# A change to a kernel

A Trainium2 kernel in raw Bass for eight cores. Each change is traced through the code before it is run; then its result is given, and at the end why.

## The inputs

From the reference program:

~~~python
D_MODEL = 1024
BATCH = 1
SEQ = 512
DEPTH = 1
SSD_EXPAND = 2
SSD_D_INNER = SSD_EXPAND * D_MODEL
SSD_HEAD_DIM = 64
SSD_HEADS = SSD_D_INNER // SSD_HEAD_DIM
SSD_GROUPS = 4
SSD_HEADS_PER_GROUP = SSD_HEADS // SSD_GROUPS
SSD_STATE = 128
SSD_CONV = 4
SSD_CHUNK = 128
SSD_BC = SSD_GROUPS * SSD_STATE
SSD_XBC = SSD_D_INNER + 2 * SSD_BC
SSD_IN = SSD_D_INNER + SSD_XBC + SSD_HEADS
SGU_WIDTH = D_MODEL
SGU_GROUPS = 8
SGU_GROUP_DIM = SGU_WIDTH // SGU_GROUPS
SGU_CHUNK = 128
SGU_IN = 2 * SGU_WIDTH
N_BRANCH = 2
GATE_IN = N_BRANCH * D_MODEL
IN_COLS = SSD_IN + SGU_IN + GATE_IN
MIX_WIDTH = SSD_D_INNER + SGU_WIDTH
D_FF = 2816
FFN_CONV = 3
NORM_EPS = 1e-6
LN_EPS = 1e-5
kernel_name = "hybrid_ssd_sgu_convffn_block"
~~~

The reference program's inputs, by name, type and shape, before any split over the cores:

~~~text
x: float32 [1, 512, 1024]
norm1_w: float32 [1, 1024]
w_in: float32 [1, 1024, 9248]
b_gate: float32 [1, 2048]
conv_a_w: float32 [1, 4, 3072]
conv_a_b: float32 [1, 3072]
dt_bias: float32 [1, 32]
a_log: float32 [1, 32]
d_skip: float32 [1, 32]
ssd_norm_w: float32 [1, 2048]
uv_b: float32 [1, 2048]
v_ln_w: float32 [1, 1024]
v_ln_b: float32 [1, 1024]
w_spatial: float32 [1, 8, 128, 128]
b_spatial: float32 [1, 8, 128]
w_branch: float32 [1, 3072, 1024]
w_out: float32 [1, 1024, 1024]
norm2_w: float32 [1, 1024]
w_up: float32 [1, 1024, 5632]
conv_f_w: float32 [1, 3, 5632]
conv_f_b: float32 [1, 5632]
w_down: float32 [1, 2816, 1024]
final_norm_w: float32 [1024]
~~~

## The kernel

This version passes the check below. Parts that the changes do not touch are left out, as marked.

~~~python
from contextlib import ExitStack
import numpy as np
import concourse.bass as bass
from concourse import mybir
F32 = mybir.dt.float32
F32R = mybir.dt.float32r
ALU = mybir.AluOpType
ACT = mybir.ActivationFunctionType
CORES = 8
P = 128
W = 512
D = 1024
S = 512
NT = S // P
KD = D // P
DI = 2048
NH, HD, NG = 32, 64, 4
HG = NH // NG
SG = 8
FF = 2816
KF = FF // P
CHUNK = 128
OWN = S // CORES
HALO = 2
ROWS = OWN + HALO
WIN = S - ROWS
CWIN = WIN - 4
VA, VB = S - P, S - P - 64
PT = NT - 1
WIN_AT = WIN - PT * P
NORM_EPS, LN_EPS = 1e-6, 1e-5
# ... lines 32 to 34 left out
C_CAW, C_CAB, C_N1, C_N2, C_SN, C_CFW, C_CFB = 0, 96, 120, 128, 136, 152, 284
NPAR = C_CFB + 44
U_B, U_C, U_X, U_Z = 0, 2, (4, 8, 12, 16), (6, 10, 14, 18)
U_V, U_U, U_GB, U_GA, U_PA, U_PB, U_WO, U_UP, U_DOWN = 20, 24, 28, 32, 36, 44, 48, 52, 74
FG = KF // 2
NU = U_DOWN + KF // 2
WARM_UP = 9
FIRST, SECOND = slice(0, 2 * W), slice(2 * W, 4 * W)
QUARTERS = slice(0, W), slice(W, 2 * W)
HALVED = NU - 2
POOL_SQUARES = 6
LOADS, HIGHS = 8, 4
NARROW = (["C"] + [f"z{j}" for j in range(NG)] + ["u0", "u1", "gb0", "gb1", "ga0", "ga1", "pa0", "pa1", "pb0", "pb1",
          "wo0", "wo1"] + [f"up{i}" for i in range(FG)])
ENDS = {"C": U_C + 1, "pa0": U_PA + 3, "pa1": U_PA + 7, "wo0": U_WO + 2, "wo1": U_WO + 3, "up0": U_UP + 2,
# ... lines 50 to 54 left out
JOBS = (["dt", "dtt", "ct"] + [f"bt{t}" for t in range(PT)] + ["sums"] + [f"seg{c}" for c in range(8)] + ["cb"])
for _j in range(NG):
    JOBS += [f"xt{_j}{t}" for t in range(NT)] + (["yt2"] if _j == 3 else [])
    JOBS += [f"st{_j}", f"yd{_j}", f"off{_j}"] + ([f"yt{_j}"] if _j != 2 else [])
JOBS += ["mix0", "mix1", "yb0", "yb1", "m0", "m1", "h0", "h1"] + [f"ut{i}" for i in range(FG)]
J = {name: n for n, name in enumerate(JOBS)}
class Steps:
    def __init__(self, eng, sem):
        self.eng, self.sem, self.k = eng, sem, 0
    def mark(self, ins):
        ins.then_inc(self.sem, 1)
        self.k += 1
        return self.k
    def wait(self, value):
        self.eng.wait_ge(self.sem, value)
    def link(self, ins):
        self.wait(self.mark(ins))
def build_program(nc):
    def given(name, shape):
        return nc.dram_tensor(name, shape, F32, kind="ExternalInput").ap()
# ... lines 75 to 86 left out
    out = nc.dram_tensor("out", (OWN, D), F32, kind="ExternalOutput").ap()
    with ExitStack() as ctx:
        def sb(name, shape, dt=F32):
            return ctx.enter_context(nc.sbuf_tensor(name, shape, dt))
        def sem(name):
            return ctx.enter_context(nc.semaphore(name))
        with nc.sbuf_tensor("raw", [P, LOADS, 4 * W], F32) as raw:
# ... lines 94 to 96 left out
        t1h = sb("t1h", [P, KD * S], F32R)
        t1l = sb("t1l", [P, KD * S], F32R)
        ident = sb("ident", [P, P])
        upto = sb("upto", [P, P])
        after = sb("after", [P, P])
        after_r = sb("after_r", [P, P], F32R)
        adt_h, adt_l = sb("adt_h", [P, NH], F32R), sb("adt_l", [P, NH], F32R)
        ones = sb("ones", [P, P])
        pick = sb("pick", [16, 8], F32R)
        par = sb("par", [P, NPAR])
        valid = sb("valid_sb", [P, NT + 1])
# ... lines 108 to 116 left out
        rsy = sb("rsy", [P, 8])
# ... lines 118 to 126 left out
        with nc.sbuf_tensor("vboth", [P, KD, P], F32R) as vboth:
# ... lines 128 to 131 left out
        cpre = sb("cpre", [P, NG, ROWS])
        with (nc.sbuf_tensor("ybh", [P, KD, ROWS], F32R) as ybh, nc.sbuf_tensor("ybl", [P, KD, ROWS], F32R) as ybl):
# ... lines 134 to 141 left out
        stage = sb("stage", [P, 4, ROWS])
# ... lines 143 to 162 left out
        flat_xw = xw[:, :, :].rearrange("p a n -> p (a n)")
# ... lines 164 to 170 left out
        kr = lambda t, o, n: t[:, o:o + n * ROWS].rearrange("p (k r) -> p k r", k=n)
        fdn = flat_xs[:, 0:KF * OWN].rearrange("p (k r) -> p k r", k=KF)
        mh, ml = kr(t1h, 0, KD), kr(t1l, 0, KD)
        o2 = KD * ROWS
        nh, nl = kr(t1h, o2, KD), kr(t1l, o2, KD)
        hh = va[0:ROWS, 0:D]
        down, down_low = va[0:OWN, 0:D], vb
        xres = lambda c: (xwin, state)[c][0:ROWS, :]
        mm_cols = mm[:, :, :].rearrange("p h r -> p (h r)")
        spare = D + SG * ROWS
        fnw = lambda c: mm_cols[0:ROWS, 0:W] if c else seg[0:ROWS, spare:spare + W]
        ups = flat_xw[0:ROWS, 0:2 * W].rearrange("p (a n) -> p a n", a=2)
        cv = seg[:, 0:8 * OWN].rearrange("p (b f n) -> p b f n", b=2, f=4)
        taps_up = seg[:, 12 * OWN:20 * OWN].rearrange("p (b f n) -> p b f n", b=2, f=4)
        th = lambda k, a, b: t1h[:, k * S + a:k * S + b]
        tl = lambda k, a, b: t1l[:, k * S + a:k * S + b]
        loaded_unit = lambda u: raw[:, u % LOADS, :]
        unit = lambda u: wlo[:, u % LOADS, :]
        high = lambda u: whi[:, u % HIGHS, :]
        wide = ctx.enter_context(nc.psum_tensor("wide", [P, 4, W], F32))
        narrow = ctx.enter_context(nc.psum_tensor("narrow", [P, 2, W], F32))
        aux = ctx.enter_context(nc.psum_tensor("aux", [P, 2, W], F32))
        ssq_bank = narrow[:, 0, 0:2 * NT].rearrange("p (t i) -> p t i", i=2)
        rb_bank = narrow[:, 1, :]
        bank = lambda job: aux[:, J[job] % 2, :]
        nbank = lambda g: narrow[0:ROWS, NARROW.index(g) % 2, :]
        loaded = [sem(f"loaded{i}") for i in range(LOADS)]
        quarter_in, half_in = ([sem(f"{part}_in{i}") for i in range(2)] for part in ("quarter", "half"))
        quarter_hi, quarter_lo = sem("quarter_hi"), sem("quarter_lo")
        hi_ready, lo_ready = sem("hi_ready"), sem("lo_ready")
        units_done = sem("units_done")
        wide_free = [sem(f"wide_free{i}") for i in range(4)]
        narrow_free = [sem(f"narrow_free{i}") for i in range(2)]
        aux_ready = sem("aux_ready")
# ... lines 205 to 222 left out
        y_ready, y_sq, ya_hi, ya_lo = sem("y_ready"), sem("y_sq"), sem("ya_hi"), sem("ya_lo")
        sp_ready, v_ready, yb_ready, yb_hi = sem("sp_ready"), sem("v_ready"), sem("yb_ready"), sem("yb_hi")
        m_done, m_hi = sem("m_done"), sem("m_hi")
        h_sq, hn_hi, hn_lo, r2_ready = sem("h_sq"), sem("hn_hi"), sem("hn_lo"), sem("r2_ready")
        f_conv, f_silu, f_prod = sem("f_conv"), sem("f_silu"), sem("f_prod")
        both_ready, vb_low, vb_sum = sem("both_ready"), sem("vb_low"), sem("vb_sum")
        down_done, down_moved = sem("down_done"), sem("down_moved")
# ... lines 230 to 232 left out
        def wait_lo(eng, u):
            eng.wait_ge(lo_ready, u + 1)
        def wait_bank(eng, job):
            eng.wait_ge(aux_ready, J[job] + 1)
        def wait_end(eng, group):
            eng.wait_ge(units_done, ENDS[group] + 1)
        free_bank = lambda job: aux_free[J[job] % 2]
        free_narrow = lambda g: narrow_free[NARROW.index(g) % 2]
        def wait_freed(eng, job):
            eng.wait_ge(free_bank(job), J[job] // 2 + 1)
        def wait_taken(eng, group):
            eng.wait_ge(free_narrow(group), NARROW.index(group) // 2 + 1)
        per_head = lambda ap, n: ap.unsqueeze(2).to_broadcast([n, HG, HD])
        by_head = lambda ap: ap.rearrange("p (h d) -> p h d", h=HG)
        by_row = lambda ap: ap[:, 0:4 * ROWS].rearrange("p (f r) -> p f r", f=4)
        block = ctx.enter_context(nc.Block())
        @block.sync
        def _(sp_eng):
            sp_eng.dma_start(par[:, :], chan).then_inc(par_in, 16)
            for u in range(NU):
                if u >= LOADS:
                    sp_eng.wait_ge(units_done, u - LOADS + 1)
                if u == 0:
                    for i, part in enumerate(QUARTERS):
                        sp_eng.dma_start(loaded_unit(0)[:, part], units[0, :, part]).then_inc(quarter_in[i], 16)
                        if i == 0:
                            sp_eng.dma_start(xk(0), x_cols[:, 0, :]).then_inc(x_in[0], 16)
                    sp_eng.dma_start(wdt, w_dt).then_inc(wdt_in, 16)
                    sp_eng.dma_start(xk(1), x_cols[:, 1, :]).then_inc(x_in[1], 16)
                    sp_eng.dma_start(loaded_unit(0)[:, SECOND], units[0, :, SECOND]).then_inc(loaded[0], 16)
                    for k in range(2, KD):
                        sp_eng.dma_start(xk(k), x_cols[:, k, :]).then_inc(x_in[k], 16)
                elif u >= HALVED:
                    sp_eng.dma_start(loaded_unit(u)[:, FIRST], units[u, :, FIRST]).then_inc(half_in[u - HALVED], 16)
                    sp_eng.dma_start(loaded_unit(u)[:, SECOND], units[u, :, SECOND]).then_inc(loaded[u % LOADS], 16)
                else:
                    sp_eng.dma_start(loaded_unit(u), units[u]).then_inc(loaded[u % LOADS], 16)
                if u == 1:
                    sp_eng.dma_start(valid[:, :], valid_in).then_inc(small_in, 16)
                    sp_eng.dma_start(heads[:, :, :].rearrange("p a n -> p (a n)"),
                                     heads_in.rearrange("a n -> (a n)").partition_broadcast(P)).then_inc(small_in, 16)
                    for r in range(2):
                        sp_eng.dma_start(bias2[8 * r:8 * r + 8, :], bias_in).then_inc(small_in, 16)
                    sp_eng.dma_start(sbias[:, :], sb_in).then_inc(small_in, 16)
            for c in range(2):
                sp_eng.wait_ge(final[c], 1)
            sp_eng.dma_start(out, down).then_inc(stored, 16)
            sp_eng.wait_ge(stored, 16)
        @block.gpsimd
        def _(pool):
            G = nc.gpsimd
            st = Steps(pool, pool_steps)
            n_root = [0]
            def root(dst, src, n):
                n_root[0] += 1
                pool.wait_ge(msq_ready, n_root[0])
                G.tensor_tensor(dst, src, minus_half[0:n, 0:dst.shape[1]], ALU.pow).then_inc(rst_ready, 1)
# ... lines 290 to 346 left out
            def gated(j):
                wait_freed(pool, f"yd{j}")
                wait_taken(pool, f"z{j}")
                G.tensor_tensor(zs[:, j % 3, :], yt[:, :], zs[:, j % 3, :], ALU.mult).then_inc(y_ready, 1)
# ... lines 351 to 367 left out
            root(rsy[0:ROWS, 3:4], msy[0:ROWS, 3:4], ROWS)
            def product(i):
                pool.wait_ge(f_silu, i + 1)
                G.tensor_tensor(fdn[:, 2 * i:2 * i + 2, :], cv[:, i % 2, 0:2, :], cv[:, i % 2, 2:4, :],
                                ALU.mult).then_inc(f_prod, 1)
            for i in range(2, FG):
                if i == 2:
                    product(0)
                product(i - 1)
            product(FG - 1)
            root(rsy[0:OWN, 4:5], msy[0:OWN, 4:5], OWN)
        @block.scalar
        def _(act):
            A = nc.scalar.activation
            nxt = [0]
            def hi_to(last):
                while nxt[0] <= min(last, U_DOWN - 1):
                    u = nxt[0]
                    if u >= HIGHS:
                        act.wait_ge(units_done, u - HIGHS + 1)
                    act.wait_ge(loaded[u % LOADS], 16 * (u // LOADS + 1))
                    part = slice(0, 4 * W) if u else SECOND
                    A(high(u)[:, part], loaded_unit(u)[:, part], ACT.Copy).then_inc(hi_ready, 1)
                    nxt[0] += 1
            col = lambda c: par[:, c:c + 1]
            def first_taps(u_end, tile):
                for f in range(4):
                    act.wait_ge(units_done, u_end + 1)
                    A(xs[:, f, :], wide[:, f, :], ACT.Identity, bias=col(C_CAB + tile + f),
                      scale=col(C_CAW + 72 + tile + f)).then_inc(first_tap, 1)
            def silus(n):
                for f in range(4):
                    act.wait_ge(conv_ready, 4 * n + f + 1)
                    A(xs[:, f, :], xs[:, f, :], ACT.Silu).then_inc(silu_ready, 1)
            def square(k):
                A(sq(k), xk(k), ACT.Square).then_inc(squares, 1)
            act.wait_ge(consts, 8)
            A(warm[:, :], minus_half[:, 0:1], ACT.Copy)
            def quarter(i):
                act.wait_ge(quarter_in[i], 16)
                A(high(0)[:, QUARTERS[i]], loaded_unit(0)[:, QUARTERS[i]], ACT.Copy).then_inc(quarter_hi, 1)
            quarter(0)
            act.wait_ge(par_in, 16)
            for k in range(KD):
                act.wait_ge(x_in[k], 16)
                A(th(k, 0, S), xk(k), ACT.Copy, scale=col(C_N1 + k)).then_inc(t1_hi, 1)
                if k == 0:
                    quarter(1)
                    act.wait_ge(wdt_in, 16)
                    A(wdts[:, :, 0:NH], wdt, ACT.Copy).then_inc(wdt_hi, 1)
                elif k <= POOL_SQUARES:
                    if k == 1:
# ... lines 420 to 424 left out
            act.wait_ge(consts, 12)
            A(after_r[:, :], after[:, :], ACT.Copy).then_inc(after_rounded, 1)
            A(pick[:, :], picked, ACT.Copy).then_inc(bias_hi, 1)
            A(bias_h.bitcast(F32R), bias2, ACT.Copy).then_inc(bias_hi, 1)
# ... lines 429 to 462 left out
            def decays(first):
                for c in range(first, first + 4):
                    wait_bank(act, f"seg{c}")
                    A(seg[:, c * 4 * ROWS:(c + 1) * 4 * ROWS], bank(f"seg{c}")[:, 0:4 * ROWS],
                      ACT.Exp).then_inc(free_bank(f"seg{c}"), 1)
# ... lines 468 to 474 left out
            def z_rows(j):
                wait_end(act, f"z{j}")
                if j == 3:
                    act.wait_ge(y_sq, 1)
                A(zs[:, j % 3, :], nbank(f"z{j}"), ACT.Silu).then_inc(free_narrow(f"z{j}"), 1)
            def window_x(j):
                wait_bank(act, f"xt{j}{PT}")
                if j:
                    wait_bank(act, f"yd{j - 1}")
                A(xwin[:, :], bank(f"xt{j}{PT}"), ACT.Copy).then_inc(free_bank(f"xt{j}{PT}"), 1)
            def keep_state(j):
                wait_bank(act, f"st{j}")
                if j:
                    wait_bank(act, f"off{j - 1}")
                A(state[:, :], bank(f"st{j}"), ACT.Copy).then_inc(free_bank(f"st{j}"), 1)
            def y_split(j):
                wait_freed(act, f"yt{j}")
                A(yah[:, 4 * j:4 * j + 4, :], stage[:, :, :], ACT.Copy).then_inc(ya_hi, 1)
                act.wait_ge(y_ready, j + 1)
                A(zs[:, j % 3, :], zs[:, j % 3, :], ACT.Square, accum_out=ssq[0:ROWS, j:j + 1]).then_inc(y_sq, 1)
            def v_rows(c):
                cut = slice(c * W, (c + 1) * W)
                act.wait_ge(units_done, U_V + 2 * c + 2)
                A(vb[:, cut], wide[64:P, 2 * c + 1, :], ACT.Copy).then_inc(vb_low, 1)
                A(va[:, cut], wide[:, 2 * c, :], GELU).then_inc(wide_free[2 * c], 1)
            def v_second(c):
                cut = slice(c * W, (c + 1) * W)
                act.wait_ge(vb_sum, c + 1)
                A(vb[:, cut], vb[:, cut], GELU).then_inc(wide_free[2 * c + 1], 1)
            GELU = ACT.Gelu_apprx_tanh
# ... lines 505 to 545 left out
            def u_rows(c):
                wait_end(act, f"u{c}")
                A(uu[:, c * W:(c + 1) * W], nbank(f"u{c}"), GELU).then_inc(free_narrow(f"u{c}"), 1)
            def gate_rows(name, dst, c):
                wait_end(act, f"{name}{c}")
                A(dst[:, c * W:(c + 1) * W], nbank(f"{name}{c}"),
                  ACT.Sigmoid).then_inc(free_narrow(f"{name}{c}"), 1)
            hi_to(ENDS["u0"] + 3)
            u_rows(0)
# ... lines 555 to 564 left out
            gate_rows("ga", ga, 1)
            def split_bank(job, dst, done):
                wait_bank(act, job)
                A(dst, by_row(bank(job)), ACT.Copy).then_inc(done, 1)
            hi_to(U_PA + 7)
            for c in range(2):
                split_bank(f"yb{c}", ybh[:, 4 * c:4 * c + 4, :], yb_hi)
            hi_to(U_PB + 4)
            split_bank("m0", mh[:, 0:4, :], m_hi)
            hi_to(U_WO + 3)
            split_bank("m1", mh[:, 4:8, :], m_hi)
            def split_h(c, buf):
                wait_freed(act, f"h{c}")
                A(nh[:, 4 * c:4 * c + 4, :], buf[:, :, :], ACT.Copy).then_inc(hn_hi, 1)
                if c:
                    act.wait_ge(h_sq, 1)
                A(sink, hh[:, c * W:(c + 1) * W], ACT.Square, accum_out=ssq[0:ROWS, 8 + c:9 + c]).then_inc(h_sq, 1)
            hi_to(ENDS["wo0"] + 4)
            split_h(0, stage)
            hi_to(ENDS["wo1"] + 4)
            split_h(1, cpre)
            def up_rows(i):
                wait_end(act, f"up{i}")
                if i >= 2:
                    wait_bank(act, f"ut{i - 2}")
                A(ups[:, i % 2, :], nbank(f"up{i}"), ACT.Copy,
                  scale=rsy[0:ROWS, 5:6]).then_inc(free_narrow(f"up{i}"), 1)
            def silu_up(i):
                act.wait_ge(f_conv, i + 1)
                A(cv[:, i % 2, 0:2, :], cv[:, i % 2, 0:2, :], ACT.Silu).then_inc(f_silu, 1)
            hi_to(ENDS["up0"] + 2)
            act.wait_ge(r2_ready, 1)
            for i in range(FG):
                e = ENDS[f"up{i}"]
                hi_to(e + 2)
                up_rows(i)
                if i == 2:
                    silu_up(0)
                if i >= 2:
                    hi_to(e + 3)
                    silu_up(i - 1)
            hi_to(U_DOWN + 5)
            silu_up(FG - 1)
            hi_to(NU - 1)
            for c in range(2):
                act.wait_ge(down_done, c + 1)
                A(down_low[:, c * W:(c + 1) * W], wide[OWN:2 * OWN, c, :], ACT.Copy).then_inc(down_moved, 1)
            for c in range(2):
                act.wait_ge(out_sum, c + 1)
                act.wait_ge(h_sq, 2 + c)
                A(sink[0:OWN, :], down[:, c * W:(c + 1) * W], ACT.Square,
                  accum_out=ssq[0:OWN, 10 + c:11 + c]).then_inc(h_sq, 1)
            act.wait_ge(rst_ready, 5)
            act.wait_ge(weighted, 2)
            A(down[:, W:D], fnw(1)[0:OWN, :], ACT.Copy, scale=rsy[0:OWN, 4:5]).then_inc(final[1], 1)
        @block.vector
        def _(dve):
            V = nc.vector
            st = Steps(dve, dve_steps)
            nxt = [0]
            def lo_to(last):
                while nxt[0] <= min(last, U_DOWN - 1):
                    u = nxt[0]
                    part = slice(0, 4 * W) if u else SECOND
                    dve.wait_ge(hi_ready, u + 1)
                    V.tensor_tensor(unit(u)[:, part], loaded_unit(u)[:, part], high(u)[:, part].bitcast(F32),
                                    ALU.subtract).then_inc(lo_ready, 1)
                    nxt[0] += 1
            col = lambda c: par[:, c:c + 1]
            cols = lambda c, n: par[:, c:c + 4].unsqueeze(2).to_broadcast([P, 4, n])
            all_tiles = lambda ap: ap.unsqueeze(1).to_broadcast([P, NT, NH])
            def add_square(k):
                dve.wait_ge(*((squares, k + 1) if k < POOL_SQUARES else (pool_squares, k - POOL_SQUARES + 1)))
                if k > 1:
                    st.wait(k - 1)
                assert st.mark(V.tensor_tensor(sq(0), sq(0), sq(k), ALU.add)) == k
            def quarter(i):
                dve.wait_ge(quarter_hi, i + 1)
                part = QUARTERS[i]
                V.tensor_tensor(unit(0)[:, part], loaded_unit(0)[:, part], high(0)[:, part].bitcast(F32),
                                ALU.subtract).then_inc(quarter_lo, 1)
            quarter(0)
            dve.wait_ge(par_in, 16)
            for k in range(KD):
                dve.wait_ge(t1_hi, k + 1)
                V.scalar_tensor_tensor(tl(k, 0, S), xk(k), col(C_N1 + k), th(k, 0, S).bitcast(F32), ALU.mult,
                                       ALU.subtract).then_inc(t1_lo, 1)
                if k == 0:
                    quarter(1)
                    dve.wait_ge(wdt_hi, 1)
                    V.tensor_tensor(wdts[:, :, NH:2 * NH], wdt, wdts[:, :, 0:NH].bitcast(F32),
                                    ALU.subtract).then_inc(wdt_lo, 1)
                if k > 1:
                    if k == 2:
# ... lines 659 to 673 left out
            def normed_low(k):
                dve.wait_ge(t1_hi, KD + k + 1)
                V.tensor_tensor(tl(k, 0, S), xk(k), th(k, 0, S).bitcast(F32), ALU.subtract).then_inc(t1_lo, 1)
# ... lines 677 to 761 left out
            def turned_y(j):
                wait_bank(dve, f"yt{j}")
                if j:
                    dve.wait_ge(ya_lo, j)
                V.tensor_tensor(stage[:, :, :], by_row(bank(f"yt{j}")), cols(C_SN + 4 * j, ROWS),
                                ALU.mult).then_inc(free_bank(f"yt{j}"), 1)
            def turned_y_low(j):
                dve.wait_ge(ya_hi, j + 1)
                V.tensor_tensor(yal[:, 4 * j:4 * j + 4, :], stage[:, :, :], yah[:, 4 * j:4 * j + 4, :].bitcast(F32),
                                ALU.subtract).then_inc(ya_lo, 1)
            def weighted_x(j):
                if j:
                    wait_bank(dve, f"st{j - 1}")
                for t in range(PT):
                    wait_bank(dve, f"xt{j}{t}")
                    V.tensor_tensor(by_head(xw[:, t, :]), by_head(bank(f"xt{j}{t}")),
                                    per_head(wgt[:, t, j * HG:(j + 1) * HG], P),
                                    ALU.mult).then_inc(free_bank(f"xt{j}{t}"), 1)
            def scan(j):
                wait_bank(dve, f"off{j}")
                if j:
                    dve.wait_ge(y_ready, j)
                V.tensor_tensor(by_head(yt[:, :]), by_head(bank(f"off{j}")[0:ROWS, :]),
                                per_head(er[0:ROWS, PT, j * HG:(j + 1) * HG], ROWS),
                                ALU.mult).then_inc(free_bank(f"off{j}"), 1)
                wait_freed(dve, f"off{j}")
                V.tensor_tensor(yt[:, :], yt[:, :], bank(f"yd{j}")[0:ROWS, :], ALU.add).then_inc(free_bank(f"yd{j}"), 1)
# ... lines 789 to 809 left out
            def v_add(c):
                cut = slice(c * W, (c + 1) * W)
                dve.wait_ge(vb_low, c + 1)
                V.tensor_tensor(vb[:, cut], wide[0:64, 2 * c + 1, :], vb[:, cut], ALU.add).then_inc(vb_sum, 1)
# ... lines 814 to 849 left out
            def mean_square(dst, a, b, n):
                total = ssq[0:dst.shape[0], 15:16]
                st.link(V.tensor_tensor(total, a, b, ALU.add))
                V.tensor_scalar(dst, total, 1.0 / n, NORM_EPS, ALU.mult, ALU.add).then_inc(msq_ready, 1)
# ... lines 854 to 856 left out
            def low_bank(job, done, n, dst, top):
                dve.wait_ge(done, n)
                V.tensor_tensor(dst, by_row(bank(job)), top.bitcast(F32), ALU.subtract).then_inc(free_bank(job), 1)
            lo_to(U_PA + 3)
            for c in range(2):
                wait_bank(dve, f"mix{c}")
                V.tensor_tensor(yb[:, c * W:(c + 1) * W].rearrange("p (g d) -> p g d", g=4),
                                bank(f"mix{c}")[0:ROWS, :].rearrange("p (g d) -> p g d", g=4),
                                sbias[:, 4 * c:4 * c + 4].unsqueeze(2).to_broadcast([ROWS, 4, P]),
                                ALU.add).then_inc(free_bank(f"mix{c}"), 1)
            dve.wait_ge(rst_ready, 3)
            def branch_a(c):
                lo_to(ENDS[f"pa{c}"] + 1)
                wait_end(dve, f"pa{c}")
                wait_taken(dve, f"ga{c}")
                cut = slice(c * W, (c + 1) * W)
                V.scalar_tensor_tensor(mg[:, cut], nbank(f"pa{c}"), rsy[0:ROWS, 0:1], ga[:, cut], ALU.mult,
                                       ALU.mult).then_inc(free_narrow(f"pa{c}"), 1)
            branch_a(0)
            lo_to(U_PA + 7)
# ... lines 877 to 879 left out
            for c in range(2):
# ... lines 881 to 883 left out
                wait_taken(dve, f"gb{c}")
                V.tensor_tensor(ptmp, nbank(f"pb{c}"), gb[:, cut], ALU.mult).then_inc(free_narrow(f"pb{c}"), 1)
                wait_taken(dve, f"pb{c}")
                wait_taken(dve, f"pa{c}")
# ... lines 888 to 895 left out
            def residual(c):
                wait_end(dve, f"wo{c}")
                V.tensor_tensor(hh[:, c * W:(c + 1) * W], nbank(f"wo{c}"), xres(c),
                                ALU.add).then_inc(free_narrow(f"wo{c}"), 1)
            def turned_h(c, buf):
                wait_bank(dve, f"h{c}")
                V.tensor_tensor(buf[:, :, :], by_row(bank(f"h{c}")), cols(C_N2 + 4 * c, ROWS),
                                ALU.mult).then_inc(free_bank(f"h{c}"), 1)
            def turned_h_low(c, buf):
                dve.wait_ge(hn_hi, c + 1)
                V.tensor_tensor(nl[:, 4 * c:4 * c + 4, :], buf[:, :, :], nh[:, 4 * c:4 * c + 4, :].bitcast(F32),
                                ALU.subtract).then_inc(hn_lo, 1)
            lo_to(ENDS["wo0"] + 2)
            residual(0)
            turned_h(0, stage)
            turned_h_low(0, stage)
            residual(1)
            lo_to(ENDS["wo1"] + 2)
            turned_h(1, cpre)
            turned_h_low(1, cpre)
            dve.wait_ge(h_sq, 2)
            mean_square(msy[0:ROWS, 3:4], ssq[0:ROWS, 8:9], ssq[0:ROWS, 9:10], D)
            lo_to(U_UP + 2)
            dve.wait_ge(rst_ready, 4)
            V.tensor_tensor(rsy[0:ROWS, 5:6], rsy[0:ROWS, 3:4], valid[0:ROWS, NT:NT + 1], ALU.mult).then_inc(r2_ready, 1)
            def conv_up(i):
                wait_bank(dve, f"ut{i}")
                if i >= 2:
                    dve.wait_ge(f_prod, i - 1)
                halves = lambda ap: ap.rearrange("p (a f) n -> p a f n", a=2)
                per_channel = lambda c: (par[:, c:c + 2 * KF].rearrange("p (a k) -> p a k", a=2)[:, :, 2 * i:2 * i + 2]
                                         .unsqueeze(3).to_broadcast([P, 2, 2, OWN]))
                src, dst = halves(by_row(bank(f"ut{i}"))), halves(cv[:, i % 2, :, :])
                near, far = halves(taps_up[:, 0, :, :]), halves(taps_up[:, 1, :, :])
                tap = lambda n, to: V.tensor_tensor(to, src[:, :, :, n:n + OWN], per_channel(C_CFW + 44 * n), ALU.mult)
                if i:
                    dve.wait_ge(f_conv, i)
                own, one = st.mark(tap(2, dst)), st.mark(tap(1, near))
                tap(0, far).then_inc(free_bank(f"ut{i}"), 1)
                st.wait(own)
                own = st.mark(V.tensor_tensor(dst, dst, per_channel(C_CFB), ALU.add))
                wait_freed(dve, f"ut{i}")
                st.wait(one)
                st.link(V.tensor_tensor(near, near, far, ALU.add))
                st.wait(own)
                V.tensor_tensor(dst, dst, near, ALU.add).then_inc(f_conv, 1)
            for i in range(2, FG):
                if i == 2:
                    lo_to(ENDS["up1"] + 2)
                    conv_up(0)
                lo_to(ENDS[f"up{i}"] + 1)
                conv_up(i - 1)
            lo_to(U_DOWN + 3)
            conv_up(FG - 1)
            lo_to(NU - 1)
            dve.wait_ge(fnw_in, 32)
            for c in range(2):
                cut = slice(c * W, (c + 1) * W)
                dve.wait_ge(down_moved, c + 1)
                V.tensor_tensor(down[:, cut], wide[0:OWN, c, :], down_low[:, cut], ALU.add).then_inc(out_sum, 1)
            for c in range(2):
                dve.wait_ge(out_sum, c + 1)
                V.tensor_tensor(fnw(c)[0:OWN, :], down[:, c * W:(c + 1) * W], fnw(c)[0:OWN, :],
                                ALU.mult).then_inc(weighted, 1)
            dve.wait_ge(h_sq, 4)
            mean_square(msy[0:OWN, 4:5], ssq[0:OWN, 10:11], ssq[0:OWN, 11:12], D)
            dve.wait_ge(weighted, 1)
            dve.wait_ge(rst_ready, 5)
            V.tensor_scalar(down[:, 0:W], fnw(0)[0:OWN, :], rsy[0:OWN, 4:5], None, ALU.mult).then_inc(final[0], 1)
        @block.tensor
        def _(pe):
            MM = nc.tensor.matmul
            turn = nc.tensor.transpose
            n_job = [0]
            def job(name):
                n = n_job[0]
                assert JOBS[n] == name, (JOBS[n], name)
                if n >= 2:
                    pe.wait_ge(aux_free[n % 2], n // 2)
                n_job[0] += 1
                return aux[:, n % 2, :]
            def weights(u, kk, w0, w1, of):
                return of(u)[:, kk * W + w0:kk * W + w1]
            def by_channels(u, half, use, between=lambda kk: None):
                if u:
                    wait_lo(pe, u)
# ... lines 982 to 1014 left out
            def open_narrow(name):
                n = NARROW.index(name)
                if n >= 2:
                    pe.wait_ge(narrow_free[n % 2], n // 2)
            win_h = lambda half: lambda kk: th(4 * half + kk, WIN, S)
            win_l = lambda half: lambda kk: tl(4 * half + kk, WIN, S)
            def window(name, u, half, biased=None, between=lambda kk: None):
                if half == 0:
                    open_narrow(name)
                by_places(u, [(nbank(name), win_h(half), win_l(half))], half == 0, half == 1,
                          biased if half == 0 else None, between)
            part = lambda t, q: lambda kk: t[:, 4 * q + kk, :]
            def deep(name, u, q, n, ah, al, between=lambda kk: None):
                if q == 0:
                    open_narrow(name)
                by_places(u, [(nbank(name), part(ah, q), part(al, q))], q == 0, q == n - 1, None, between)
# ... lines 1031 to 1035 left out
                def between(kk):
                    k = 4 * half + kk
                    if k == 0:
                        pe.wait_ge(wdt_lo, 1)
                    for i, a in enumerate((th, tl)):
                        ins = MM(b_dt[0:2 * NH, :], wdts[:, k, :], a(k, 0, S), start=k == 0 and i == 0,
                                 stop=k == KD - 1 and i == 1)
                    ins.then_inc(slice_used if k < KD - 1 else aux_ready, 1)
                    if k == 3:
                        pe.wait_ge(dve_steps, KD - 1)
                        for t in range(NT):
                            ins = MM(ssq_bank[:, t, :], sq(0)[:, t * P:(t + 1) * P], ones[:, 0:2], start=True,
                                     stop=True)
                        ins.then_inc(ssq_ready, 1)
                    if k == 4:
                        pe.wait_ge(diag_ready, NT)
                        MM(rb_bank, ones[:, :], diag[:, :], start=True, stop=True).then_inc(rb_ready, 1)
# ... lines 1053 to 1065 left out
            def c_places(kk):
                if kk == 3:
                    b = job("ct")
                    wait_taken(pe, "C")
                    for f in range(4):
                        ins = turn(b[:, f * (S - CWIN):(f + 1) * (S - CWIN)], crow[:, f * P:(f + 1) * P],
                                   ident[0:S - CWIN, 0:S - CWIN])
                    ins.then_inc(aux_ready, 1)
            def b_places(t):
                if t == PT:
                    return
                if t == 0:
                    pe.wait_ge(silu_ready, 4)
                b = job(f"bt{t}")
                for g in range(NG):
                    ins = turn(b[:, g * P:(g + 1) * P], xs[:, g, t * P:(t + 1) * P], ident[:, :])
                ins.then_inc(aux_ready, 1)
# ... lines 1083 to 1092 left out
            def segments(c):
                b = job(f"seg{c}")
                pe.wait_ge(after_rounded, 1)
                pe.wait_ge(vseg_ready, 2 * c + 2)
                for part in (yah, yal):
                    ins = MM(b[:, 0:4 * ROWS], after_r[:, :], vseg(part, c).rearrange("p a r -> p (a r)"),
                             start=part is yah, stop=part is yal)
                ins.then_inc(aux_ready, 1)
            window("z0", U_Z[0], 0)
            window("z0", U_Z[0] + 1, 1, None, segments)
            def places(j):
                def between(t):
                    if t == 0:
                        pe.wait_ge(silu_ready, 4 * (j + 2))
                    b = job(f"xt{j}{t}")
                    for f in range(4):
                        ins = turn(b[:, f * P:(f + 1) * P], xs[:, f, t * P:(t + 1) * P], ident[:, :])
                    ins.then_inc(aux_ready, 1)
                return between
# ... lines 1112 to 1127 left out
            def from_state(j):
                b = job(f"off{j}")
                wait_freed(pe, f"st{j}")
                MM(b[0:ROWS, :], cwin[:, j, :], state[:, :], start=True, stop=True).then_inc(aux_ready, 1)
            def turn_rows(name, src, c, ready, n):
                b = job(name)
                pe.wait_ge(ready, n)
                for f in range(4):
                    ins = turn(b[:, f * ROWS:(f + 1) * ROWS], src[0:ROWS, c * W + f * P:c * W + (f + 1) * P],
                               ident[0:ROWS, 0:ROWS])
                ins.then_inc(aux_ready, 1)
            def before(j):
                def between(kk):
                    if j == 1:
                        segments(4 + kk)
                        if kk == 3:
                            b = job("cb")
                            pe.wait_ge(cwin_ready, 1)
                            pe.wait_ge(bwin_ready, 1)
                            for g in range(NG):
                                ins = MM(b[:, g * ROWS:(g + 1) * ROWS], bwin[:, g, :], cwin[:, g, :], start=True, stop=True)
                            ins.then_inc(aux_ready, 1)
                    elif kk == 0:
                        from_state(j - 2)
                    elif kk == 3 and j < NG:
                        turn_rows(f"yt{j - 2}", zs[:, (j - 2) % 3, :], 0, y_ready, j - 1)
# ... lines 1154 to 1205 left out
            def mix():
                pe.wait_ge(sp_ready, 1)
                pe.wait_ge(v_ready, 2)
                for c in range(2):
                    b = job(f"mix{c}")
                    for g in range(4 * c, 4 * c + 4):
                        cut = b[0:ROWS, (g % 4) * P:(g % 4 + 1) * P]
                        MM(cut, sp[:, g, :], va[:, g * P:(g + 1) * P], start=True, stop=False)
                        ins = MM(cut, sp2[:, g, :], vb[:, g * P:(g + 1) * P], start=False, stop=True)
                    ins.then_inc(aux_ready, 1)
            pe.wait_ge(ya_lo, NG)
            for c in range(2):
# ... lines 1218 to 1224 left out
            for c in range(2):
                for q in range(2):
                    wait_freed(pe, f"yb{q}")
                    deep(f"pb{c}", U_PB + 2 * c + q, q, 2, ybh, ybl)
                    if (c, q) == (1, 0):
                        turn_rows("m0", mg, 0, m_done, 1)
            wait_freed(pe, "m0")
            deep("wo0", U_WO, 0, 2, mh, ml)
            turn_rows("m1", mg, 1, m_done, 2)
            deep("wo1", U_WO + 1, 0, 2, mh, ml)
            wait_freed(pe, "m1")
            deep("wo0", U_WO + 2, 1, 2, mh, ml)
            def turn_h(c):
                n = NARROW.index(f"wo{c}")
                return lambda kk: turn_rows(f"h{c}", hh, c, narrow_free[n % 2], n // 2 + 1) if kk == 1 else None
            deep("wo1", U_WO + 3, 1, 2, mh, ml, turn_h(0))
            pe.wait_ge(hn_lo, 1)
            deep("up0", U_UP, 0, 2, nh, nl, turn_h(1))
            deep("up1", U_UP + 1, 0, 2, nh, nl)
            pe.wait_ge(hn_lo, 2)
            deep("up0", U_UP + 2, 1, 2, nh, nl)
            deep("up1", U_UP + 3, 1, 2, nh, nl)
            def turn_up(i):
                turn_rows(f"ut{i}", ups[:, i % 2, :], 0, free_narrow(f"up{i}"), NARROW.index(f"up{i}") // 2 + 1)
            turn_up(0)
            for i in range(2, FG):
                deep(f"up{i}", U_UP + 2 * i, 0, 2, nh, nl)
                turn_up(i - 1)
                deep(f"up{i}", U_UP + 2 * i + 1, 1, 2, nh, nl)
            for d in range(KF // 2):
                u = U_DOWN + d
                last = d == KF // 2 - 1
# ... lines 1257 to 1259 left out
                if u < HALVED:
                    pe.wait_ge(loaded[u % LOADS], 16 * (u // LOADS + 1))
                pe.wait_ge(f_prod, d + 1)
                for c in range(2):
                    if u >= HALVED:
                        if c == 0:
                            pe.wait_ge(half_in[u - HALVED], 16)
                        else:
                            pe.wait_ge(loaded[u % LOADS], 16 * (u // LOADS + 1))
                    for kk in range(2):
                        ins = MM(wide[kk * OWN:(kk + 1) * OWN, c, :], fdn[:, 2 * d + kk, :],
# ... lines 1271 to 1275 left out
                        ins.then_inc(down_done, 1)
                if not last:
                    ins.then_inc(units_done, 1)
                if d == 0:
                    turn_up(FG - 1)
            assert n_job[0] == len(JOBS)
def lay_units(w_in, w_branch, w_out, w_up, w_down):
    units = np.empty((NU, P, 4, W), np.float32)
    def quad(u, w, k0, cols):
        units[u] = w[k0 * P:(k0 + 4) * P, cols].reshape(4, P, W).transpose(1, 0, 2)
    def group(u, w, c0, depth=2):
        for q in range(depth):
            quad(u + q, w, 4 * q, slice(c0, c0 + W))
    group(U_B, w_in, B0)
    group(U_C, w_in, C0)
    for j in range(NG):
        group(U_X[j], w_in, X0 + j * W)
        group(U_Z[j], w_in, Z0 + j * W)
    for c in range(2):
        for u, c0 in ((U_V, V0), (U_U, U0), (U_GB, GB0), (U_GA, GA0)):
            group(u + 2 * c, w_in, c0 + c * W)
        group(U_PB + 2 * c, w_branch[DI:], c * W)
        group(U_PA + 4 * c, w_branch[:DI], c * W, 4)
        for q in range(2):
            quad(U_WO + 2 * q + c, w_out, 4 * q, slice(c * W, (c + 1) * W))
    for i in range(FG):
        cols = np.r_[2 * i * P:(2 * i + 2) * P, FF + 2 * i * P:FF + (2 * i + 2) * P]
        for q in range(2):
            quad(U_UP + 2 * q + i if i < 2 else U_UP + 2 * i + q, w_up, 4 * q, cols)
    for d in range(KF // 2):
        units[U_DOWN + d] = w_down[2 * d * P:(2 * d + 2) * P].reshape(2, P, 2, W).transpose(1, 2, 0, 3).reshape(P, 4, W)
    return units.reshape(NU, P, 4 * W)
# ... lines 1308 to 1331 left out
        valid = np.zeros((P, NT + 1), np.float32)
# ... lines 1333 to 1355 left out
~~~

## The check

Each version is built for the chip and then run in the instruction-level simulator with its race detector on. The run must end, and the outputs must be finite and agree with the reference within bounds. A version can fail by a data race, a semaphore race, a deadlock, NaN or inf, wrong values, a read of memory that it has not written, or a refusal by the build. The simulator fills memory that was never written with NaN and refuses most reads of bytes that still belong to an earlier tile.

## Change 1, to the kernel above

~~~diff
--- before.py
+++ after.py
@@ -56,7 +56,7 @@
 for _j in range(NG):
     JOBS += [f"xt{_j}{t}" for t in range(NT)] + (["yt2"] if _j == 3 else [])
     JOBS += [f"st{_j}", f"yd{_j}", f"off{_j}"] + ([f"yt{_j}"] if _j != 2 else [])
-JOBS += ["mix0", "mix1", "yb0", "yb1", "m0", "m1", "h0", "h1"] + [f"ut{i}" for i in range(FG)]
+JOBS += ["mix0", "mix1", "yb0", "yb1", "m0", "m1", "h0", "h1", "rows2"]
 J = {name: n for n, name in enumerate(JOBS)}
 class Steps:
     def __init__(self, eng, sem):
@@ -171,15 +171,16 @@
         kr = lambda t, o, n: t[:, o:o + n * ROWS].rearrange("p (k r) -> p k r", k=n)
         fdn = flat_xs[:, 0:KF * OWN].rearrange("p (k r) -> p k r", k=KF)
         mh, ml = kr(t1h, 0, KD), kr(t1l, 0, KD)
-        o2 = KD * ROWS
-        nh, nl = kr(t1h, o2, KD), kr(t1l, o2, KD)
+        n2 = lambda k: (stage, cpre)[k // 4][:, k % 4, :]
         hh = va[0:ROWS, 0:D]
         down, down_low = va[0:OWN, 0:D], vb
         xres = lambda c: (xwin, state)[c][0:ROWS, :]
         mm_cols = mm[:, :, :].rearrange("p h r -> p (h r)")
         spare = D + SG * ROWS
         fnw = lambda c: mm_cols[0:ROWS, 0:W] if c else seg[0:ROWS, spare:spare + W]
-        ups = flat_xw[0:ROWS, 0:2 * W].rearrange("p (a n) -> p a n", a=2)
+        scaled = flat_xw[:, 0:2 * 4 * ROWS].rearrange("p (b f r) -> p b f r", b=2, f=4)
+        row_scale = flat_xw[:, 2 * 4 * ROWS:2 * 4 * ROWS + ROWS]
+        row_diag = flat_xw[0:ROWS, 2 * 4 * ROWS + ROWS:2 * 4 * ROWS + 2 * ROWS]
         cv = seg[:, 0:8 * OWN].rearrange("p (b f n) -> p b f n", b=2, f=4)
         taps_up = seg[:, 12 * OWN:20 * OWN].rearrange("p (b f n) -> p b f n", b=2, f=4)
         th = lambda k, a, b: t1h[:, k * S + a:k * S + b]
@@ -194,6 +195,7 @@
         rb_bank = narrow[:, 1, :]
         bank = lambda job: aux[:, J[job] % 2, :]
         nbank = lambda g: narrow[0:ROWS, NARROW.index(g) % 2, :]
+        up_bank = lambda i: narrow[:, NARROW.index(f"up{i}") % 2, :]
         loaded = [sem(f"loaded{i}") for i in range(LOADS)]
         quarter_in, half_in = ([sem(f"{part}_in{i}") for i in range(2)] for part in ("quarter", "half"))
         quarter_hi, quarter_lo = sem("quarter_hi"), sem("quarter_lo")
@@ -223,7 +225,7 @@
         y_ready, y_sq, ya_hi, ya_lo = sem("y_ready"), sem("y_sq"), sem("ya_hi"), sem("ya_lo")
         sp_ready, v_ready, yb_ready, yb_hi = sem("sp_ready"), sem("v_ready"), sem("yb_ready"), sem("yb_hi")
         m_done, m_hi = sem("m_done"), sem("m_hi")
-        h_sq, hn_hi, hn_lo, r2_ready = sem("h_sq"), sem("hn_hi"), sem("hn_lo"), sem("r2_ready")
+        h_sq, n2_ready, r2_ready, rows_ready = sem("h_sq"), sem("n2_ready"), sem("r2_ready"), sem("rows_ready")
         f_conv, f_silu, f_prod = sem("f_conv"), sem("f_silu"), sem("f_prod")
         both_ready, vb_low, vb_sum = sem("both_ready"), sem("vb_low"), sem("vb_sum")
         down_done, down_moved = sem("down_done"), sem("down_moved")
@@ -370,18 +372,15 @@
                 pool.wait_ge(f_silu, i + 1)
                 G.tensor_tensor(fdn[:, 2 * i:2 * i + 2, :], cv[:, i % 2, 0:2, :], cv[:, i % 2, 2:4, :],
                                 ALU.mult).then_inc(f_prod, 1)
-            for i in range(2, FG):
-                if i == 2:
-                    product(0)
-                product(i - 1)
-            product(FG - 1)
+            for i in range(FG):
+                product(i)
             root(rsy[0:OWN, 4:5], msy[0:OWN, 4:5], OWN)
         @block.scalar
         def _(act):
             A = nc.scalar.activation
             nxt = [0]
             def hi_to(last):
-                while nxt[0] <= min(last, U_DOWN - 1):
+                while nxt[0] <= min(last, U_UP - 1):
                     u = nxt[0]
                     if u >= HIGHS:
                         act.wait_ge(units_done, u - HIGHS + 1)
@@ -573,39 +572,20 @@
             split_bank("m0", mh[:, 0:4, :], m_hi)
             hi_to(U_WO + 3)
             split_bank("m1", mh[:, 4:8, :], m_hi)
-            def split_h(c, buf):
-                wait_freed(act, f"h{c}")
-                A(nh[:, 4 * c:4 * c + 4, :], buf[:, :, :], ACT.Copy).then_inc(hn_hi, 1)
+            def square_h(c):
+                act.wait_ge(narrow_free[NARROW.index(f"wo{c}") % 2], NARROW.index(f"wo{c}") // 2 + 1)
                 if c:
                     act.wait_ge(h_sq, 1)
                 A(sink, hh[:, c * W:(c + 1) * W], ACT.Square, accum_out=ssq[0:ROWS, 8 + c:9 + c]).then_inc(h_sq, 1)
-            hi_to(ENDS["wo0"] + 4)
-            split_h(0, stage)
-            hi_to(ENDS["wo1"] + 4)
-            split_h(1, cpre)
-            def up_rows(i):
-                wait_end(act, f"up{i}")
-                if i >= 2:
-                    wait_bank(act, f"ut{i - 2}")
-                A(ups[:, i % 2, :], nbank(f"up{i}"), ACT.Copy,
-                  scale=rsy[0:ROWS, 5:6]).then_inc(free_narrow(f"up{i}"), 1)
+            square_h(0)
+            square_h(1)
+            wait_bank(act, "rows2")
+            A(row_scale, bank("rows2")[:, 0:ROWS], ACT.Copy).then_inc(rows_ready, 1)
             def silu_up(i):
                 act.wait_ge(f_conv, i + 1)
                 A(cv[:, i % 2, 0:2, :], cv[:, i % 2, 0:2, :], ACT.Silu).then_inc(f_silu, 1)
-            hi_to(ENDS["up0"] + 2)
-            act.wait_ge(r2_ready, 1)
             for i in range(FG):
-                e = ENDS[f"up{i}"]
-                hi_to(e + 2)
-                up_rows(i)
-                if i == 2:
-                    silu_up(0)
-                if i >= 2:
-                    hi_to(e + 3)
-                    silu_up(i - 1)
-            hi_to(U_DOWN + 5)
-            silu_up(FG - 1)
-            hi_to(NU - 1)
+                silu_up(i)
             for c in range(2):
                 act.wait_ge(down_done, c + 1)
                 A(down_low[:, c * W:(c + 1) * W], wide[OWN:2 * OWN, c, :], ACT.Copy).then_inc(down_moved, 1)
@@ -623,7 +603,7 @@
             st = Steps(dve, dve_steps)
             nxt = [0]
             def lo_to(last):
-                while nxt[0] <= min(last, U_DOWN - 1):
+                while nxt[0] <= min(last, U_UP - 1):
                     u = nxt[0]
                     part = slice(0, 4 * W) if u else SECOND
                     dve.wait_ge(hi_ready, u + 1)
@@ -897,57 +877,48 @@
                 wait_end(dve, f"wo{c}")
                 V.tensor_tensor(hh[:, c * W:(c + 1) * W], nbank(f"wo{c}"), xres(c),
                                 ALU.add).then_inc(free_narrow(f"wo{c}"), 1)
-            def turned_h(c, buf):
+            def turned_h(c):
                 wait_bank(dve, f"h{c}")
-                V.tensor_tensor(buf[:, :, :], by_row(bank(f"h{c}")), cols(C_N2 + 4 * c, ROWS),
-                                ALU.mult).then_inc(free_bank(f"h{c}"), 1)
-            def turned_h_low(c, buf):
-                dve.wait_ge(hn_hi, c + 1)
-                V.tensor_tensor(nl[:, 4 * c:4 * c + 4, :], buf[:, :, :], nh[:, 4 * c:4 * c + 4, :].bitcast(F32),
-                                ALU.subtract).then_inc(hn_lo, 1)
-            lo_to(ENDS["wo0"] + 2)
+                V.tensor_tensor((stage, cpre)[c][:, :, :], by_row(bank(f"h{c}")), cols(C_N2 + 4 * c, ROWS),
+                                ALU.mult).then_inc(n2_ready, 1)
+            lo_to(U_UP - 1)
             residual(0)
-            turned_h(0, stage)
-            turned_h_low(0, stage)
+            turned_h(0)
             residual(1)
-            lo_to(ENDS["wo1"] + 2)
-            turned_h(1, cpre)
-            turned_h_low(1, cpre)
+            turned_h(1)
             dve.wait_ge(h_sq, 2)
             mean_square(msy[0:ROWS, 3:4], ssq[0:ROWS, 8:9], ssq[0:ROWS, 9:10], D)
-            lo_to(U_UP + 2)
             dve.wait_ge(rst_ready, 4)
-            V.tensor_tensor(rsy[0:ROWS, 5:6], rsy[0:ROWS, 3:4], valid[0:ROWS, NT:NT + 1], ALU.mult).then_inc(r2_ready, 1)
+            st.link(V.tensor_tensor(rsy[0:ROWS, 5:6], rsy[0:ROWS, 3:4], valid[0:ROWS, NT:NT + 1], ALU.mult))
+            V.tensor_scalar(row_diag, ident[0:ROWS, 0:ROWS], rsy[0:ROWS, 5:6], None, ALU.mult).then_inc(r2_ready, 1)
+            dve.wait_ge(rows_ready, 1)
             def conv_up(i):
-                wait_bank(dve, f"ut{i}")
                 if i >= 2:
                     dve.wait_ge(f_prod, i - 1)
                 halves = lambda ap: ap.rearrange("p (a f) n -> p a f n", a=2)
                 per_channel = lambda c: (par[:, c:c + 2 * KF].rearrange("p (a k) -> p a k", a=2)[:, :, 2 * i:2 * i + 2]
                                          .unsqueeze(3).to_broadcast([P, 2, 2, OWN]))
-                src, dst = halves(by_row(bank(f"ut{i}"))), halves(cv[:, i % 2, :, :])
+                wait_end(dve, f"up{i}")
+                rows = scaled[:, i % 2, :, :]
+                V.tensor_tensor(rows, by_row(up_bank(i)), row_scale.unsqueeze(1).to_broadcast([P, 4, ROWS]),
+                                ALU.mult).then_inc(free_narrow(f"up{i}"), 1)
+                wait_taken(dve, f"up{i}")
+                src, dst = halves(rows), halves(cv[:, i % 2, :, :])
                 near, far = halves(taps_up[:, 0, :, :]), halves(taps_up[:, 1, :, :])
                 tap = lambda n, to: V.tensor_tensor(to, src[:, :, :, n:n + OWN], per_channel(C_CFW + 44 * n), ALU.mult)
                 if i:
                     dve.wait_ge(f_conv, i)
                 own, one = st.mark(tap(2, dst)), st.mark(tap(1, near))
-                tap(0, far).then_inc(free_bank(f"ut{i}"), 1)
+                two = st.mark(tap(0, far))
                 st.wait(own)
                 own = st.mark(V.tensor_tensor(dst, dst, per_channel(C_CFB), ALU.add))
-                wait_freed(dve, f"ut{i}")
+                st.wait(two)
                 st.wait(one)
                 st.link(V.tensor_tensor(near, near, far, ALU.add))
                 st.wait(own)
                 V.tensor_tensor(dst, dst, near, ALU.add).then_inc(f_conv, 1)
-            for i in range(2, FG):
-                if i == 2:
-                    lo_to(ENDS["up1"] + 2)
-                    conv_up(0)
-                lo_to(ENDS[f"up{i}"] + 1)
-                conv_up(i - 1)
-            lo_to(U_DOWN + 3)
-            conv_up(FG - 1)
-            lo_to(NU - 1)
+            for i in range(FG):
+                conv_up(i)
             dve.wait_ge(fnw_in, 32)
             for c in range(2):
                 cut = slice(c * W, (c + 1) * W)
@@ -1238,19 +1209,32 @@
                 n = NARROW.index(f"wo{c}")
                 return lambda kk: turn_rows(f"h{c}", hh, c, narrow_free[n % 2], n // 2 + 1) if kk == 1 else None
             deep("wo1", U_WO + 3, 1, 2, mh, ml, turn_h(0))
-            pe.wait_ge(hn_lo, 1)
-            deep("up0", U_UP, 0, 2, nh, nl, turn_h(1))
-            deep("up1", U_UP + 1, 0, 2, nh, nl)
-            pe.wait_ge(hn_lo, 2)
-            deep("up0", U_UP + 2, 1, 2, nh, nl)
-            deep("up1", U_UP + 3, 1, 2, nh, nl)
-            def turn_up(i):
-                turn_rows(f"ut{i}", ups[:, i % 2, :], 0, free_narrow(f"up{i}"), NARROW.index(f"up{i}") // 2 + 1)
-            turn_up(0)
+            def up_unit(i, u, half, between=lambda kk: None):
+                name = f"up{i}"
+                if half == 0:
+                    open_narrow(name)
+                pe.wait_ge(loaded[u % LOADS], 16 * (u // LOADS + 1))
+                pe.wait_ge(n2_ready, half + 1)
+                for kk in range(4):
+                    for f in range(4):
+                        for t in range(2):
+                            ins = MM(up_bank(i)[t * 64:(t + 1) * 64, f * ROWS:(f + 1) * ROWS],
+                                     weights(u, kk, f * P + t * 64, f * P + (t + 1) * 64, loaded_unit),
+                                     n2(4 * half + kk), start=half == 0 and kk == 0 and f == 0,
+                                     stop=half == 1 and kk == 3 and f == 3)
+                    if kk == 3:
+                        ins.then_inc(units_done, 1)
+                    between(kk)
+            up_unit(0, U_UP, 0, turn_h(1))
+            up_unit(1, U_UP + 1, 0)
+            up_unit(0, U_UP + 2, 1)
+            b = job("rows2")
+            pe.wait_ge(r2_ready, 1)
+            MM(b[:, 0:ROWS], ones[0:ROWS, :], row_diag, start=True, stop=True).then_inc(aux_ready, 1)
+            up_unit(1, U_UP + 3, 1)
             for i in range(2, FG):
-                deep(f"up{i}", U_UP + 2 * i, 0, 2, nh, nl)
-                turn_up(i - 1)
-                deep(f"up{i}", U_UP + 2 * i + 1, 1, 2, nh, nl)
+                up_unit(i, U_UP + 2 * i, 0)
+                up_unit(i, U_UP + 2 * i + 1, 1)
             for d in range(KF // 2):
                 u = U_DOWN + d
                 last = d == KF // 2 - 1
@@ -1276,8 +1260,6 @@
                         ins.then_inc(down_done, 1)
                 if not last:
                     ins.then_inc(units_done, 1)
-                if d == 0:
-                    turn_up(FG - 1)
             assert n_job[0] == len(JOBS)
 def lay_units(w_in, w_branch, w_out, w_up, w_down):
     units = np.empty((NU, P, 4, W), np.float32)
~~~

### Trace

1. The hunks in order.
- JOBS: the `ut{i}` jobs go and one job `rows2` comes last.
- Views: `nh`, `nl` and `ups` go. `n2` (over `stage` and `cpre`), `scaled`, `row_scale` and `row_diag` (over `flat_xw`) come.
- `up_bank(i)`: all 128 partitions of a narrow bank.
- Semaphores: `hn_hi`, `hn_lo` go; `n2_ready`, `rows_ready` come.
- Pool: `product(i)` runs in a plain loop over FG.
- ACT: `hi_to` stops at U_UP - 1. `split_h` becomes `square_h`, `up_rows` goes, and a copy of `rows2` into `row_scale` comes.
- DVE: `lo_to` stops at U_UP - 1. `turned_h` increments another semaphore, `row_diag` is new, and `conv_up` reads the narrow bank.
- PE: `up_unit` in fp32 straight from `raw`, job `rows2`, and no `turn_up`.

2. Job numbers. dt 0, dtt 1, ct 2, bt0-2 3 to 5, sums 6, seg0-7 7 to 14, cb 15. Group 0 takes 16 to 23 and group 1 takes 24 to 31. Group 2 takes 32 to 38 (no yt2). Group 3 takes xt 39 to 42, yt2 43, st3 44, yd3 45, off3 46, yt3 47. Then mix0 48, mix1 49, yb0 50, yb1 51, m0 52, m1 53, h0 54, h1 55, rows2 56. Both asserts on names and the final `n_job[0] == len(JOBS)` (57) fit.

3. PSUM flags in `up_unit`. Do four column groups in one bank destroy each other? `start=half == 0 and kk == 0 and f == 0` is true once for t = 0 (partitions 0 to 63) and once for t = 1 (64 to 127). Each clears its own two quadrants over the bank. The f = 1, 2, 3 matmuls at kk = 0 find clear bits and overwrite, and later kk accumulate. This is the first idiom for two groups in one bank that the Trainium skill's PSUM page allows: the first flag only on the first matmul issued there, with disjoint columns. 4 * 66 = 264 columns lie within 512. The values are sound.

4. Operands. The weights are a [128, 64] slice of `raw`, F32, and the moving operand is `stage` or `cpre`, F32 by the default of `sb`, [128, 66]. The output starts at partition 0 or 64 and is 64 wide, as the down matmuls already place theirs. The column slice `f * P + t * 64` gives channel f*128 + t*64 + p at partition t*64 + p, the layout that `by_row` gives to the taps. Nothing here is illegal.

5. Loads without hi/lo. Unit 52 sits in slot 4. The wait is `16 * (52 // 8 + 1)` = 112 on `loaded[4]`, the seventh load of that slot. SP issues the next load there (unit 60) only at `units_done` 53, which the kk = 3 matmul of unit 52 gives. The order of units is 52, 53, 54, 55, and then pairs, so `units_done` counts each unit. This closes on `if kk == 3: ins.then_inc(units_done, 1)`.

6. Narrow banks. wo0 is index 15 (bank 1), wo1 16 (bank 0), up0 17 (bank 1), up1 18 (bank 0). `open_narrow("up0")` waits `narrow_free[1]` >= 8, given by `residual(0)`. up1 waits `narrow_free[0]` >= 9, given by `residual(1)`. `square_h` waits for the same values 8 and 9, so it reads finished `hh` rows. No ACT or DVE access meets a PE write in those banks.

7. DVE up to h. `lo_to(U_UP - 1)` wants `hi_ready` up to 52, which ACT's `hi_to(U_WO + 3)` supplies once `units_done` reaches 48; that is the end of pb, which waits for nothing later on DVE. Then `residual(0)` needs the end of unit 50, and `turned_h(0)` needs job h0, issued inside unit 51. Unit 52 waits `n2_ready` >= 1 from `turned_h(0)`. These links all move forward.

8. The aux banks. Which increments left with the removed code? The old `turned_h` ended with `.then_inc(free_bank(f"h{c}"), 1)`. The new one ends with `ALU.mult).then_inc(n2_ready, 1)`. So h0 and h1 no longer count in `aux_free[0]` and `aux_free[1]`. Who waits for those counts? `job` holds `if n >= 2: pe.wait_ge(aux_free[n % 2], n // 2)`.

9. By hand. h0 is 54: wait `aux_free[0]` >= 27, from the even jobs 0, 2, ..., 52, which are 27 jobs; m0 is the last, so it passes. h1 is 55: wait `aux_free[1]` >= 27, from 1, 3, ..., 53, again 27, so it passes. rows2 is 56: wait `aux_free[0]` >= 28. The 28th increment would be that of job 54, h0, and no line gives it any more. In the base, ut0 had number 56 and the same wait, and h0's release met it.

10. Could another increment fill the gap? The printed convention is one release per job, since `wait_freed` waits for exactly `J // 2 + 1`. An extra one in the lines left out, which are unchanged, would have let job waits pass one release early. The base `split_h` waited with `wait_freed(act, "h0")` for 28 to be sure that `turned_h(0)` had written `stage`, so a spare count would have left that unguarded. The only later candidate is ACT's copy of `rows2`, which increments `rows_ready` and runs after the job. The count stays at 27.

11. What then happens. PE issues units 52, 53 and 54. Unit 54 needs `n2_ready` >= 2, given by `turned_h(1)`, since h1 was issued inside unit 52. PE then stops at `b = job("rows2")`. ACT stops at `wait_bank(act, "rows2")` for `aux_ready` 57. DVE goes through `mean_square`, `row_diag` and `r2_ready`, and stops at `dve.wait_ge(rows_ready, 1)`. Pool stops at `f_silu`. SP stops where `units_done` stays at 55. None of them can free `aux_free[0]`.

12. Something before it? `row_diag` and `row_scale` lie in `flat_xw` at columns 528 to 659. The last earlier reader of those columns is `branch_a(1)` on DVE, through `ga`, many ordered links earlier. `stage` and `cpre` are written at the place where the base wrote them. `rsy` column 5 is linked before `row_diag` reads it. `ones[0:ROWS, :]` with `row_diag` is a legal fp32 matmul with K = 66.

13. The remaining part. `conv_up` waits `wait_end`, writes `scaled`, and waits `wait_taken` before the taps. At up0 that is `narrow_free[1]` >= 9, which its own increment gives. That part is sound but never reached.

14. Weighing. The arithmetic of the new path and its bank flags hold, and no earlier race or refusal was found. The missing release of bank 0 after h0 is certain on every schedule. The forecast is a deadlock: PE waits for `aux_free[0]` to reach 28 while it can reach only 27, and ACT, DVE, Pool and SP wait behind it.

Verdict before the run: it deadlocks (chance of passing: 3 in 100).

### Result

The version deadlocked.

~~~text
DeadlockException: Deadlock detected!
simulate(): machine quiescent with 29 timeline(s) still parked — deadlock:
  core 0 I-1407: parked on SemWait { wait: SyncWait { sync_type: semaphore, id: 187, ant_name: Some("rows_ready"), wait_mode: sem_ge_imm, wait_value: Some(1), wait_reg: None }, receive_overhead_ns: 11 }
  core 0 I-188: parked on SemWait { wait: SyncWait { sync_type: semaphore, id: 116, ant_name: Some("units_done"), wait_mode: sem_ge_imm, wait_value: Some(56), wait_reg: None }, receive_overhead_ns: 0 }
  core 0 I-3205: parked on SemWait { wait: SyncWait { sync_type: semaphore, id: 124, ant_name: Some("aux_free0"), wait_mode: sem_ge_imm, wait_value: Some(28), wait_reg: None }, receive_overhead_ns: 12 }
  core 0 I-389: parked on SemWait { wait: SyncWait { sync_type: semaphore, id: 189, ant_name: Some("f_silu"), wait_mode: sem_ge_imm, wait_value: Some(1), wait_reg: None }, receive_overhead_ns: 35 }
[cut]
~~~

## Trying a fix

Steps 8 to 11 found this fault: I-3205 is job 56, `rows2`, parked on `aux_free0` 28, with `rows_ready` 1, `f_silu` 1 and `units_done` 56 behind it; the message is cut. `turned_h` must release its bank; that same count can guard `n2` for PE.

~~~diff
--- before.py
+++ after.py
@@ -226,5 +226,5 @@
         sp_ready, v_ready, yb_ready, yb_hi = sem("sp_ready"), sem("v_ready"), sem("yb_ready"), sem("yb_hi")
         m_done, m_hi = sem("m_done"), sem("m_hi")
-        h_sq, n2_ready, r2_ready, rows_ready = sem("h_sq"), sem("n2_ready"), sem("r2_ready"), sem("rows_ready")
+        h_sq, r2_ready, rows_ready = sem("h_sq"), sem("r2_ready"), sem("rows_ready")
         f_conv, f_silu, f_prod = sem("f_conv"), sem("f_silu"), sem("f_prod")
         both_ready, vb_low, vb_sum = sem("both_ready"), sem("vb_low"), sem("vb_sum")
@@ -881,5 +881,5 @@
                 wait_bank(dve, f"h{c}")
                 V.tensor_tensor((stage, cpre)[c][:, :, :], by_row(bank(f"h{c}")), cols(C_N2 + 4 * c, ROWS),
-                                ALU.mult).then_inc(n2_ready, 1)
+                                ALU.mult).then_inc(free_bank(f"h{c}"), 1)
             lo_to(U_UP - 1)
             residual(0)
@@ -1215,5 +1215,5 @@
                     open_narrow(name)
                 pe.wait_ge(loaded[u % LOADS], 16 * (u // LOADS + 1))
-                pe.wait_ge(n2_ready, half + 1)
+                wait_freed(pe, f"h{half}")
                 for kk in range(4):
                     for f in range(4):
~~~

Jobs 54 and 55 bring both `aux_free` counts to 28. That opens `rows2`, and `wait_freed` on h0 or h1 waits for exactly 28, so PE reads `stage` or `cpre` only after its write. No later job releases these banks. The risk is in the path never fully reached before: the `flat_xw` views against left-out aliases, the flags of the shared narrow bank, and `conv_up`. The printed orderings there hold, which outweighs it. Chance of passing: 85 in 100.

The patched version passed the check.

The run confirms that the restored release opens `rows2` and that nothing behind it fails in the simulator; the patched version was not run on a chip. The patch cures the fault and gives up no overlap, only the semaphore `n2_ready`. Keeping `n2_ready` and releasing the bank in a later DVE instruction that waits for it, placed before `dve.wait_ge(rows_ready, 1)`, should also do; that was not run. No run tested the `wait_freed` hunk alone.

## Why change 1 failed

The rule that decides the case is in `job`: `if n >= 2: pe.wait_ge(aux_free[n % 2], n // 2)`. It demands one release from each earlier job of the same parity, whatever other semaphore its reader increments. Before the change `turned_h` gave that release itself, and ACT's `wait_freed` used the same count to guard `stage` and `cpre`.

A chip would hang too (not run). The Trainium skill's page on debugging hangs lists an unsatisfiable semaphore wait as a usual cause.

The trace in hindsight. The forecast of a deadlock was right. Steps 8 and 9 decided it, and both hold: the release removed from `turned_h`, then 27 even jobs from 0 to 52 against a wait for 28.

Step 10 partly rested on lines left out, where an extra release could have stood. The parked wait settles that none filled the gap. Step 12's claim about the last reader of `xw` also leaned on lines left out. The pass of the patched version does not show which reader is the last, but it shows no race on the new views. It also bears out the flags of step 3 and the `conv_up` waits of step 13, for the simulator only.

To carry over. When a change swaps the semaphore that a bank's last reader increments, recount every later wait on the old semaphore. Here only `rows2`, two places after h0, needed a lost release; no job after h1 needed the other.
